# A change to a kernel

A Trainium2 kernel in Tile for eight cores. Each change is traced through the code before it is run; then its result is given, and at the end why.

## The inputs

From the reference program:

~~~python
D_MODEL = 1024
BATCH = 1
SEQ = 1024
DEPTH = 1
GRID_W = 64
N_HEADS = 8
HEAD_DIM = 64
ATTN_WIDTH = N_HEADS * HEAD_DIM
CONV_WIDTH = D_MODEL // 2
CONV_K = 3
WIN_ROWS_MAX = 8
WIN_COLS = 16
Q_COL_BLOCK = 16
KEY_COL_SPAN = 32
D_FF = 4 * D_MODEL
EPS = 1e-6
NEG_INF = -1e30
PROJ_SPLITS = [ATTN_WIDTH, ATTN_WIDTH, ATTN_WIDTH, CONV_WIDTH, CONV_WIDTH, CONV_WIDTH, D_MODEL]
PROJ_WIDTH = 3 * ATTN_WIDTH + 3 * CONV_WIDTH + 2 * D_MODEL
kernel_name = "hybrid_natten2d_shortconv_gated_encoder"
_drawn_inputs = setup_float32
def setup_float32(seed: int = 0) -> dict:
    key = jax.random.key(0)
    ks = jax.random.split(key, 16)
    f32 = jnp.float32
    def nrm(k, shape, scale):
        return jax.random.normal(k, shape, f32) * scale
    return {
        "x": nrm(ks[0], (BATCH, SEQ, D_MODEL), 1.0),
        "norm1_g": 1.0 + nrm(ks[1], (DEPTH, D_MODEL), 0.02),
        "w_in": nrm(ks[2], (DEPTH, D_MODEL, PROJ_WIDTH), D_MODEL ** -0.5),
        "q_norm_g": 1.0 + nrm(ks[3], (DEPTH, HEAD_DIM), 0.02),
        "k_norm_g": 1.0 + nrm(ks[4], (DEPTH, HEAD_DIM), 0.02),
        "rpb": nrm(ks[5], (DEPTH, N_HEADS, 2 * WIN_ROWS_MAX - 1, 2 * WIN_COLS - 1), 0.5),
        "conv_w": nrm(ks[6], (DEPTH, CONV_K, CONV_WIDTH), CONV_K ** -0.5),
        "w_attn_branch": nrm(ks[7], (DEPTH, ATTN_WIDTH, D_MODEL), ATTN_WIDTH ** -0.5),
        "w_conv_branch": nrm(ks[8], (DEPTH, CONV_WIDTH, D_MODEL), CONV_WIDTH ** -0.5),
        "w_o": nrm(ks[9], (DEPTH, D_MODEL, D_MODEL), D_MODEL ** -0.5),
        "norm2_g": 1.0 + nrm(ks[10], (DEPTH, D_MODEL), 0.02),
        "w_mlp_in": nrm(ks[11], (DEPTH, D_MODEL, D_FF), D_MODEL ** -0.5),
        "w_mlp_out": nrm(ks[12], (DEPTH, D_FF, D_MODEL), D_FF ** -0.5),
    }
def setup_float32(seed=0):
    import zlib
    import numpy as np
    out = dict(_drawn_inputs(seed))
    spreads = {}
    factors = {'norm1_g': 2.842, 'q_norm_g': 22.906, 'k_norm_g': 28.354, 'norm2_g': 12.19, 'rpb': 34.065}
    for name, (base, spread) in spreads.items():
        noise = np.random.default_rng([zlib.crc32(name.encode()), seed]).standard_normal(out[name].shape)
        drawn = base * np.exp(spread * noise) if base else spread * noise
        out[name] = __import__('jax').numpy.asarray(drawn.astype(out[name].dtype))
    for name, factor in factors.items():
        out[name] = (out[name] * factor).astype(out[name].dtype)
    return out
def setup_inputs():
    return {k: jnp.asarray(v).astype(jnp.bfloat16) for k, v in setup_float32(0).items()}
~~~

## The kernel

This version passes the check below.

~~~python
import contextlib
from concourse import bass, mybir
from concourse.libnrt import (
    PhysicalAddress,
    get_dma_mask_from_physical,
    logical_to_physical_core_id,
)
BF = mybir.dt.bfloat16
F32 = mybir.dt.float32
ALU = mybir.AluOpType
ACT = mybir.ActivationFunctionType
AX = mybir.AxisListType
PSUM = bass.MemoryType.PSUM
DRAM = bass.MemoryType.DRAM
GROUP = [list(range(8))]
ARMS = 256
EPS = 1e-6
NEG = -1e30
def input_shard_spec():
    eight = ("core_a", "core_b", "hbm")
    return {
        "x": (None, eight, None),
        "rpb": (None, eight, None, None),
        "conv_w": (None, None, eight),
        "w_mlp_in": (None, None, "hbm"),
        "w_mlp_out": (None, "hbm", None),
    }
def phys(arm, rank):
    lg = arm.logical - arm.logical % 8 + rank
    return logical_to_physical_core_id(lg, arm.node_id_4, trn_type="TRN2")
def bits(mask):
    return [e for e in range(16) if mask >> e & 1]
def kernel(tc, ins, outs):
    nc = tc.nc
    with contextlib.ExitStack() as es:
        build(tc, nc, ins, outs, es)
def build(tc, nc, ins, outs, es):
    x = ins["x"][0]
    w_in = ins["w_in"][0]
    out = outs[0][0]
    w_mi = ins["w_mlp_in"][0]
    w_mo = ins["w_mlp_out"][0]
    cst = es.enter_context(tc.tile_pool(name="cst", bufs=1))
    wts = es.enter_context(tc.tile_pool(name="wts", bufs=1))
    act = es.enter_context(tc.tile_pool(name="act", bufs=1))
    wrk = es.enter_context(tc.tile_pool(name="wrk", bufs=2))
    sml = es.enter_context(tc.tile_pool(name="sml", bufs=4))
    dram = es.enter_context(tc.tile_pool(name="scr", bufs=1, space=DRAM))
    ps = es.enter_context(tc.tile_pool(name="ps", bufs=8, space=PSUM))
    E = mybir.EngineType
    man = contextlib.ExitStack()
    man.enter_context(tc.manual_schedule(engines={E.PE, E.Activation, E.DVE, E.Pool, E.SP}))
    xall = act.tile([128, 2, 8, 512], BF, name="xall")
    msall3 = act.tile([128, 8, 2], F32, name="msall")
    msall = msall3[:, :, 0]
    rs = msall3[:, :, 1]
    oown = act.tile([128, 8, 64], BF, name="oown")
    yown = act.tile([128, 4, 128], BF, name="yown")
    npeer = act.tile([128, 8, 128], BF, name="npeer")
    prec = act.tile([128, 1024], BF, name="prec")
    chunks = ((0, 512), (512, 768), (768, 1024))
    gaths = []
    for i, (c0, c1) in enumerate(chunks):
        gath = act.tile([128, 8, c1 - c0], BF, name=f"gath{i}")
        gaths.append(gath)
    xo = cst.tile([128, 1024], BF, name="xo")
    nc.sync.dma_start(xo[:, 0:512], x[:, 0:512])
    nc.scalar.dma_start(xo[:, 512:1024], x[:, 512:1024])
    pr1 = cst.tile([8, 128], BF, name="pr1")
    prm = cst.tile([24, 128], BF, name="prm")
    prq = cst.tile([2, 128], BF, name="prq")
    rp = cst.tile([15, 128], BF, name="rp")
    warm = cst.tile([128, 512], BF, name="warm")
    nc.vector.memset(warm[:], 0.0)
    nc.vector.memset(rp[:], 0.0)
    nc.vector.memset(prq[:], 0.0)
    nc.vector.memset(prm[:], 0.0)
    warm1 = cst.tile([128, 1], BF, name="warm1")
    nc.vector.memset(warm1[:], 1.0)
    onesb = cst.tile([128, 128], BF, name="onesb")
    nc.vector.memset(onesb[:], 1.0)
    onesf = cst.tile([64, 128], F32, name="onesf")
    nc.vector.memset(onesf[:], 1.0)
    mhalf = cst.tile([128, 8], F32, name="mhalf")
    nc.vector.memset(mhalf[:], -0.5)
    tiny = cst.tile([128, 1], F32, name="tiny")
    nc.vector.memset(tiny[:], 0.0)
    pid_sp = nc.sync.partition_id()
    pid_act = nc.scalar.partition_id()
    wqkv = wts.tile([128, 8, 192], BF, name="wqkv")
    wcv = wts.tile([128, 8, 192], BF, name="wcv")
    src = w_in[:, 0:3072].rearrange("(k p) (s n) -> p k s n", p=128, s=6)
    for k in range(8):
        eng = nc.scalar if k % 2 == 0 else nc.sync
        pid = pid_act if k % 2 == 0 else pid_sp
        eng.dma_start(
            wqkv[:, k, :].rearrange("p (s j) -> p s j", s=3),
            src[:, k, 0:3, bass.ds(pid * 64, 64)],
        )
    dummy = cst.tile([128, 1], F32, name="dummy")
    nc.scalar.activation(dummy[:], tiny[:], ACT.Exp)
    nc.gpsimd.dma_start(pr1[:], ins["norm1_g"][0].rearrange("(k p) -> k p", p=128))
    nc.gpsimd.dma_start(prq[0:1, 0:64], ins["q_norm_g"][0:1])
    nc.gpsimd.dma_start(prq[1:2, 0:64], ins["k_norm_g"][0:1])
    idf = cst.tile([128, 128], F32, name="idf")
    nc.gpsimd.memset(idf[:], 0.0)
    nc.gpsimd.affine_select(out=idf[:], in_=idf[:], compare_op=ALU.not_equal, fill=1.0, base=0, pattern=[[-1, 128]], channel_multiplier=1)
    idb = cst.tile([128, 128], BF, name="idb")
    nc.vector.tensor_copy(idb[:], idf[:])
    nc.gpsimd.dma_start(rp[:, 48:79], ins["rpb"][0, 0])
    cc = es.enter_context(
        tc.collective(
            replica_groups=GROUP,
            shared_outs=[xall[:], msall3[:], oown[:], yown[:], npeer[:], prec[:]] + [g[:] for g in gaths],
            sems=10,
        )
    )
    wscr = dram.tile([15, 128], BF, name="wscr")
    nc.gpsimd.dma_start(wscr[:], rp[:])
    pw = ps.tile([128, 512], F32, name="ps")
    def keep_warm(n):
        for _ in range(n):
            nc.tensor.matmul(pw[:], warm[:, 0:128], warm[:], start=True, stop=True)
    keep_warm(6)
    pp0 = ps.tile([128, 8], BF, name="ps")
    nc.tensor.transpose(pp0[:], pr1[:], idb[0:8, 0:8])
    g1 = cst.tile([128, 8], F32, name="g1")
    nc.vector.tensor_copy(g1[:], pp0[:])
    xoT = act.tile([128, 8, 128], BF, name="xoT")
    pus = []
    for h in range(2):
        pu = ps.tile([128, 4, 128], BF, name="ps")
        for k in range(4):
            nc.tensor.transpose(pu[:, k, :], xo[:, (h * 4 + k) * 128 : (h * 4 + k + 1) * 128], idb[:])
        pus.append(pu)
    junk = cst.tile([128, 512], BF, name="junk")
    junk2 = cst.tile([128, 512], BF, name="junk2")
    ssa = cst.tile([128, 1], F32, name="ssa")
    ssb = cst.tile([128, 1], F32, name="ssb")
    msb = cst.tile([128, 1], F32, name="msb")
    mro = cst.tile([128, 2], F32, name="mro")
    rso = mro[:, 1:2]
    for h in range(2):
        nc.vector.tensor_copy(xoT[:, 4 * h : 4 * h + 4, :], pus[h][:])
    nc.scalar.activation(junk[:], xo[:, 512:1024], ACT.Square, accum_out=ssa[:])
    nc.vector.tensor_tensor_reduce(junk2[:], xo[:, 0:512], xo[:, 0:512], 1.0, 0.0, ALU.mult, ALU.add, ssb[:])
    nc.vector.tensor_scalar(msb[:], ssb[:], 1.0 / 1024, EPS, ALU.mult, ALU.add)
    def gather_half(h):
        inc = cc.remote_dma_broadcast_einops(
            xall[:, h], xoT[:, h * 4 : h * 4 + 4, :].rearrange("p k n -> p (k n)"), remote_sem=cc.sems[7 + h], repeat="R p f -> S p R f"
        )
        cc.wait_inc(cc.sems[7 + h], inc, acquire=[xall[:, h]])
    gather_half(0)
    flip = cst.tile([64, 128], BF, name="flip")
    nc.gpsimd.memset(flip[:], 0.0)
    nc.gpsimd.affine_select(out=flip[:].rearrange("p (a b) -> p a b", a=2), in_=flip[:].rearrange("p (a b) -> p a b", a=2), compare_op=ALU.not_equal, fill=1.0, base=-63, pattern=[[0, 2], [1, 64]], channel_multiplier=1)
    for k in range(5):
        nc.vector.tensor_scalar(wqkv[:, k, :], wqkv[:, k, :], g1[:, k : k + 1], None, ALU.mult)
    nc.vector.tensor_scalar(mro[:, 0:1], ssa[:], 1.0 / 1024, msb[:], ALU.mult, ALU.add)
    nc.gpsimd.tensor_tensor(rso, mro[:, 0:1], mhalf[:, 0:1], ALU.pow)
    inc = cc.remote_dma_broadcast_einops(msall3[:], mro[:], remote_sem=cc.sems[9], repeat="R p f -> S p R f")
    cc.wait_inc(cc.sems[9], inc, acquire=[msall3[:]])
    gather_half(1)
    msk = cst.tile([128, 64], F32, name="msk")
    mskb = cst.tile([128, 64], BF, name="mskb")
    sent = nc.gpsimd.memset(msk[:], 0.0).ins
    toep = cst.tile([64, 15, 64], BF, name="toep")
    wap = wscr[:]
    nc.gpsimd.dma_start(toep[:], bass.AP(wap.tensor, wap.offset, [[1, 64], [128, 15], [1, 64]]))
    for h in (0, 64):
        nc.gpsimd.affine_select(out=msk[h : h + 64, 0:48], in_=msk[h : h + 64, 0:48], compare_op=ALU.is_ge, fill=NEG, base=8, pattern=[[1, 48]], channel_multiplier=-1)
        nc.gpsimd.affine_select(out=msk[h : h + 64, 16:64], in_=msk[h : h + 64, 16:64], compare_op=ALU.is_ge, fill=NEG, base=7 - 16, pattern=[[-1, 48]], channel_multiplier=1)
    nc.gpsimd.dma_start(prm[18:21, 0:64], ins["conv_w"][0])
    nc.gpsimd.dma_start(prm[8:16, :], ins["norm2_g"][0].rearrange("(k p) -> k p", p=128))
    loads = []
    def wload(dst, srcap, after=None):
        ins_ = nc.sync.dma_start(dst, srcap).ins
        dep = after if after is not None else (loads[-3] if len(loads) >= 3 else None)
        if dep is not None:
            tc.add_manual_dep(ins_, dep.name, mybir.DependencyInfo(mybir.DependencyClass.Sync, mybir.DependencyReason.DATA))
        loads.append(ins_)
    for k in range(8):
        wload(
            wcv[:, k, :].rearrange("p (s j) -> p s j", s=3),
            src[:, k, 3:6, bass.ds(pid_sp * 64, 64)],
            after=sent,
        )
    wgt = wts.tile([128, 8, 2048], BF, name="wgt")
    gsrc = w_in[:, 3072:5120].rearrange("(k p) n -> p k n", p=128)
    wa = wts.tile([128, 4, 1024], BF, name="wa")
    wc = wts.tile([128, 4, 1024], BF, name="wc")
    wo = wts.tile([128, 8, 1024], BF, name="wo")
    wmi = wts.tile([128, 8, 2048], BF, name="wmi")
    for c in (0, 2, 1, 3):
        for h in range(2):
            f = c * 512 + h * 256
            wload(wgt[:, :, f : f + 256], gsrc[:, :, f : f + 256])
    for dst, nm in ((wc, "w_conv_branch"), (wa, "w_attn_branch")):
        bsrc = ins[nm][0].rearrange("(k p) n -> p k n", p=128)
        for h in range(2):
            wload(dst[:, 2 * h : 2 * h + 2, :], bsrc[:, 2 * h : 2 * h + 2, :])
    osrc = ins["w_o"][0].rearrange("(k p) n -> p k n", p=128)
    for h in range(4):
        wload(wo[:, 2 * h : 2 * h + 2, :], osrc[:, 2 * h : 2 * h + 2, :])
    misrc = w_mi.rearrange("(k p) n -> p k n", p=128)
    for h in range(8):
        wload(wmi[:, :, h * 256 : h * 256 + 256], misrc[:, :, h * 256 : h * 256 + 256])
    diag = cst.tile([128, 128], BF, name="diag")
    nc.vector.tensor_scalar(diag[:], idb[:], rso, None, ALU.mult)
    pq0 = ps.tile([128, 2], BF, name="ps")
    nc.tensor.transpose(pq0[:], prq[:], idb[0:2, 0:2])
    keep_warm(12)
    prb = ps.tile([128, 512], F32, name="ps")
    nc.tensor.matmul(prb[:, 0:128], onesb[:], diag[:], start=True, stop=True)
    rb = cst.tile([128, 128], F32, name="rb")
    nc.scalar.copy(rb[:], prb[:, 0:128])
    keep_warm(4)
    uT = act.tile([128, 8, 128], BF, name="uT")
    for k in range(8):
        nc.vector.scalar_tensor_tensor(uT[:, k, :], xoT[:, k, :], g1[:, k : k + 1], rb[:], ALU.mult, ALU.mult)
    pg = cst.tile([128, 24], F32, name="pg")
    g2 = pg[:, 8:16]
    cwf = pg[0:64, 18:21]
    gqk = cst.tile([64, 1], F32, name="gqk")
    grow = cst.tile([128, 64], F32, name="grow")
    gg = cst.tile([128, 2], F32, name="gg")
    nc.vector.tensor_copy(gg[:], pq0[:])
    nc.vector.scalar_tensor_tensor(gqk[:], gg[0:64, 0:1], 8.0, gg[0:64, 1:2], ALU.mult, ALU.mult)
    dg = cst.tile([64, 64], F32, name="dg")
    nc.vector.tensor_scalar(dg[:], idf[0:64, 0:64], gqk[:], None, ALU.mult)
    for k in range(5, 8):
        nc.vector.tensor_scalar(wqkv[:, k, :], wqkv[:, k, :], g1[:, k : k + 1], None, ALU.mult)
    def qk_gain():
        pq1 = ps.tile([128, 512], F32, name="ps")
        nc.tensor.matmul(pq1[:, 0:64], onesf[:], dg[:], start=True, stop=True)
        nc.scalar.copy(grow[:], pq1[:, 0:64])
    def small_vectors():
        pq0 = ps.tile([128, 24], BF, name="ps")
        nc.tensor.transpose(pq0[:], prm[:], idb[0:24, 0:24])
        nc.vector.tensor_copy(pg[:], pq0[:])
    rs2 = cst.tile([128, 8], F32, name="rs2")
    nc.vector.reciprocal(rs2[:], msall)
    em = cst.tile([128, 8], F32, name="em")
    nc.vector.tensor_scalar(em[:], msall, 64 * EPS, None, ALU.mult)
    btab = cst.tile([128, 16, 64], BF, name="btab")
    bint = cst.tile([128, 9, 64], BF, name="bint")
    def bias_table():
        nc.vector.tensor_copy(mskb[:], msk[:])
        nc.vector.memset(bint[0:64, 8, :], NEG)
        nc.vector.memset(bint[64:128, 0, :], NEG)
        for d0, dn in ((0, 8), (8, 7)):
            pt = ps.tile([128, 8, 64], F32, name="ps")
            nc.tensor.matmul(pt[:, 0:dn, :], flip[:], toep[:, d0 : d0 + dn, :], start=True, stop=False)
            nc.tensor.matmul(pt[:, 0:dn, :], idb[:], mskb[:].unsqueeze(1).to_broadcast([128, dn, 64]), start=False, stop=True)
            for h in (0, 1):
                sl = slice(64 * h, 64 * h + 64)
                nc.scalar.copy(btab[sl, d0 + h : d0 + h + dn, :], pt[sl, 0:dn, :])
    def bias_inner():
        nc.gpsimd.tensor_copy(bint[0:64, 0:8, :], btab[0:64, 3:11, :])
        nc.gpsimd.tensor_copy(bint[64:128, 1:9, :], btab[64:128, 4:12, :])
    vt = act.tile([128, 8, 64], BF, name="vt")
    qT = act.tile([64, 1024], BF, name="qT")
    kT = act.tile([64, 1024], BF, name="kT")
    zT = act.tile([64, 1026], BF, name="zT")
    cT = act.tile([64, 1024], BF, name="cT")
    nc.vector.memset(zT[:, 0:1], 0.0)
    nc.vector.memset(zT[:, 1025:1026], 0.0)
    hold = {}
    def xs(t, k):
        return xall[:, k // 4, t, (k % 4) * 128 : (k % 4 + 1) * 128]
    def qkv(t2, h):
        if h == 0:
            hold["j", t2] = ps.tile([128, 2, 256], F32, name="ps")
        pj = hold["j", t2]
        for i in range(2):
            for k in range(4 * h, 4 * h + 4):
                nc.tensor.matmul(pj[:, i, 0:192], xs(2 * t2 + i, k), wqkv[:, k, :], start=i == 0 and k == 0, stop=i == 1 and k == 7)
    def qkv_e(t2):
        pj = hold["j", t2]
        sq = wrk.tile([128, 2, 128], F32, name="sq")
        nc.scalar.activation(sq[:], pj[:, :, 0:128], ACT.Square)
        s2 = sml.tile([128, 4], F32, name="s2")
        nc.vector.tensor_reduce(s2[:], sq[:].rearrange("p i (a b) -> p (i a) b", a=2), axis=AX.X, op=ALU.add)
        m2 = sml.tile([128, 2, 2], F32, name="m2")
        nc.vector.tensor_tensor(
            m2[:],
            s2[:].rearrange("p (i a) -> p i a", a=2),
            em[:, 2 * t2 : 2 * t2 + 2].unsqueeze(2).to_broadcast([128, 2, 2]),
            ALU.add,
        )
        r2 = sml.tile([128, 4], F32, name="r2")
        nc.gpsimd.tensor_tensor(r2[:], m2[:].rearrange("p i a -> p (i a)"), mhalf[:, 0:4], ALU.pow)
        for i in range(2):
            t = 2 * t2 + i
            nc.scalar.mul(vt[:, t, :], pj[:, i, 128:192], rs[:, t : t + 1])
        hold["r", t2] = r2
    def qkv_e2(t2):
        pj = hold["j", t2]
        r2 = hold["r", t2]
        qk = wrk.tile([128, 2, 128], BF, name="qk", bufs=4)
        nc.vector.tensor_tensor(
            qk[:, :, 0:64],
            pj[:, :, 0:64],
            r2[:].rearrange("p (i a) -> p i a", a=2)[:, :, 0:1].to_broadcast([128, 2, 64]),
            ALU.mult,
        )
        for i in range(2):
            nc.vector.scalar_tensor_tensor(qk[:, i, 64:128], pj[:, i, 64:128], r2[:, 2 * i + 1 : 2 * i + 2], grow[:], ALU.mult, ALU.mult)
        hold["k", t2] = qk
    def qkv_t(t2):
        qk = hold["k", t2]
        ts = slice(t2 * 256, t2 * 256 + 256)
        pq = ps.tile([128, 2, 128], BF, name="ps")
        for i in range(2):
            nc.tensor.transpose(pq[:, i, :], qk[:, i, :], idb[:])
        nc.vector.tensor_copy(qT[:, ts], pq[0:64].rearrange("p a b -> p (a b)"))
        nc.vector.tensor_copy(kT[:, ts], pq[64:128].rearrange("p a b -> p (a b)"))
    def cv(t):
        pj = ps.tile([128, 512], F32, name="ps")
        for k in range(8):
            nc.tensor.matmul(pj[:, 0:192], xs(t, k), wcv[:, k, :], start=k == 0, stop=k == 7)
        hold["p", t] = pj
    def cv_e(t):
        pj = hold["p", t]
        cm = wrk.tile([128, 64], F32, name="cm", bufs=4)
        nc.scalar.mul(cm[:], pj[:, 64:128], rs2[:, t : t + 1])
        cz = wrk.tile([128, 128], BF, name="cz", bufs=4)
        nc.scalar.mul(cz[:, 0:64], pj[:, 0:64], rs[:, t : t + 1])
        hold["c", t] = cz, cm
    def cv_z(t):
        pj = hold["p", t]
        cz, cm = hold["c", t]
        nc.vector.tensor_tensor(cz[:, 64:128], pj[:, 128:192], cm[:], ALU.mult)
    def cv_t(t):
        cz, _ = hold["c", t]
        pz = ps.tile([128, 128], BF, name="ps")
        nc.tensor.transpose(pz[:], cz[:], idb[:])
        nc.scalar.copy(cT[:, t * 128 : (t + 1) * 128], pz[0:64, :])
        nc.scalar.copy(zT[:, 1 + t * 128 : 129 + t * 128], pz[64:128, :])
    osend = act.tile([128, 8, 64], BF, name="osend")
    att = {}
    def geom(p):
        r = 2 * p
        return r, 4 <= r <= 10, min(max(r - 4, 0), 8)
    def att_s(p):
        r, inner, s = geom(p)
        n = 576 if inner else 512
        q = qT[:, p * 128 : (p + 1) * 128]
        sb = wrk.tile([128, 576], F32, name="sb")
        pa = ps.tile([128, 512], F32, name="ps")
        nc.tensor.matmul(pa[:], q, kT[:, s * 64 : s * 64 + 512], start=True, stop=True)
        mx = sml.tile([128, 1], F32, name="mx")
        if inner:
            pb = ps.tile([128, 512], F32, name="ps")
            nc.tensor.matmul(pb[:, 0:64], q, kT[:, s * 64 + 512 : s * 64 + 576], start=True, stop=True)
            bias = bint[:].rearrange("p a b -> p (a b)")
            m0 = sml.tile([128, 1], F32, name="m0")
            nc.vector.tensor_tensor_reduce(sb[:, 0:512], pa[:], bias[:, 0:512], -1.0, 3.0e38, ALU.add, ALU.min, m0[:])
            nc.vector.tensor_tensor_reduce(sb[:, 512:576], pb[:, 0:64], bias[:, 512:576], -1.0, m0[:], ALU.add, ALU.min, mx[:])
        else:
            d0 = s - r + 7
            bias = btab[:, d0 : d0 + 8, :].rearrange("p a b -> p (a b)")
            nc.vector.tensor_tensor_reduce(sb[:, 0:512], pa[:], bias, -1.0, 3.0e38, ALU.add, ALU.min, mx[:])
        att[p] = sb, mx, n
    def att_e(p):
        sb, mx, n = att[p]
        pe = wrk.tile([128, 576], BF, name="pe")
        ls = sml.tile([128, 1], F32, name="ls")
        nc.scalar.activation(pe[:, 0:n], sb[:, 0:n], ACT.Exp, bias=mx[:], scale=-1.0, accum_out=ls[:])
        att[p] = (pe, ls)
    def att_t(p):
        r, inner, s = geom(p)
        pe, ls = att[p]
        pt = ps.tile([128, 5, 128], BF, name="ps")
        pT = wrk.tile([128, 5, 128], BF, name="pT")
        for b in range(4):
            nc.tensor.transpose(pt[:, b, :], pe[:, b * 128 : (b + 1) * 128], idb[:])
        if inner:
            nc.tensor.transpose(pt[0:64, 4, :], pe[:, 512:576], idb[:])
        nc.vector.tensor_copy(pT[:, 0:4, :], pt[:, 0:4, :])
        if inner:
            nc.vector.tensor_copy(pT[0:64, 4, :], pt[0:64, 4, :])
        rl = sml.tile([128, 1], F32, name="rl")
        nc.vector.reciprocal(rl[:], ls[:])
        att[p] = (pT, rl)
    def att_o(p):
        r, inner, s = geom(p)
        pT, rl = att[p]
        po = ps.tile([128, 512], F32, name="ps")
        for b in range(4):
            nc.tensor.matmul(po[:, 0:64], pT[:, b, :], vt[:, s // 2 + b, :], start=b == 0, stop=b == 3 and not inner)
        if inner:
            nc.tensor.matmul(po[:, 0:64], pT[0:64, 4, :], vt[0:64, s // 2 + 4, :], start=False, stop=True)
        nc.scalar.mul(osend[:, p, :], po[:, 0:64], rl[:])
    gt = act.tile([128, 16, 128], BF, name="gt")
    gps = {}
    def gate(i):
        grp = (0, 2, 1, 3)[i // 4]
        j = i % 4
        if j == 0:
            gps[0] = ps.tile([128, 4, 128], F32, name="ps")
        pg_ = gps[0]
        c = (grp * 4 + j) * 128
        for k in range(8):
            nc.tensor.matmul(pg_[:, j, :], wgt[:, k, c : c + 128], uT[:, k, :], start=k == 0, stop=k == 7)
        if j == 3:
            nc.scalar.activation(gt[:, grp * 4 : grp * 4 + 4, :], pg_[:], ACT.Tanh, scale=0.5)
    ysend = act.tile([64, 8, 128], BF, name="ysend")
    yf = ysend[:].rearrange("p a b -> p (a b)")
    def conv_steps(h):
        o, e = h * 512, h * 512 + 512
        ca = wrk.tile([64, 512], F32, name="ca")
        cb = wrk.tile([64, 512], F32, name="cb")
        return [
            lambda: nc.vector.tensor_scalar(ca[:], zT[:, o:e], cwf[:, 0:1], None, ALU.mult),
            lambda: nc.vector.scalar_tensor_tensor(cb[:], zT[:, o + 1 : e + 1], cwf[:, 1:2], ca[:], ALU.mult, ALU.add),
            lambda: nc.vector.scalar_tensor_tensor(ca[:], zT[:, o + 2 : e + 2], cwf[:, 2:3], cb[:], ALU.mult, ALU.add),
            lambda: nc.vector.tensor_tensor(yf[:, o:e], ca[:], cT[:, o:e], ALU.mult),
        ]
    def conv_pool(h):
        o, e = h * 512, h * 512 + 512
        ca = wrk.tile([64, 512], F32, name="ca")
        cb = wrk.tile([64, 512], F32, name="cb")
        cd = wrk.tile([64, 512], F32, name="cd", bufs=1)
        nc.gpsimd.tensor_scalar(ca[:], zT[:, o:e], cwf[:, 0:1], None, ALU.mult)
        nc.gpsimd.tensor_scalar(cb[:], zT[:, o + 1 : e + 1], cwf[:, 1:2], None, ALU.mult)
        nc.gpsimd.tensor_scalar(cd[:], zT[:, o + 2 : e + 2], cwf[:, 2:3], None, ALU.mult)
        nc.gpsimd.tensor_tensor(ca[:], ca[:], cb[:], ALU.add)
        nc.gpsimd.tensor_tensor(cb[:], ca[:], cd[:], ALU.add)
        nc.gpsimd.tensor_tensor(yf[:, o:e], cb[:], cT[:, o:e], ALU.mult)
    def wcv_scale(ks, on_act):
        for k in ks:
            if on_act:
                nc.scalar.mul(wcv[:, k, :], wcv[:, k, :], g1[:, k : k + 1])
            else:
                nc.vector.tensor_scalar(wcv[:, k, :], wcv[:, k, :], g1[:, k : k + 1], None, ALU.mult)
    for t2 in range(4):
        qkv(t2, 0)
    qk_gain()
    qkv(0, 1)
    wcv_scale((0, 1), False)
    qkv_e(0)
    qkv(1, 1)
    wcv_scale((2, 3), False)
    qkv_e(1)
    qkv(2, 1)
    wcv_scale((4, 5), False)
    qkv_e2(0)
    wcv_scale((6, 7), False)
    qkv_e(2)
    qkv(3, 1)
    qkv_e(3)
    qkv_e2(1)
    bias_table()
    cv(0)
    qkv_t(0)
    cv(1)
    qkv_t(1)
    cv_e(0)
    cv_z(0)
    qkv_e2(2)
    cv(2)
    cv_e(1)
    cv_z(1)
    bias_inner()
    gates_left = list(range(16))
    def fill(n):
        for _ in range(min(n, len(gates_left))):
            gate(gates_left.pop(0))
    steps = []
    for p in range(8):
        att_s(p)
        if p == 0:
            qkv_e2(3)
            small_vectors()
        t = p + 2
        if t < 8:
            cv_e(t)
        att_e(p)
        if p > 0:
            att_t(p - 1)
        if t < 8:
            cv_z(t)
        for f in steps[:2]:
            f()
        del steps[:2]
        if p < 2:
            qkv_t(p + 2)
        if p < 5:
            cv(p + 3)
            fill(1 if p > 0 else 0)
        else:
            fill(3)
        if p == 0:
            cv_t(0)
            cv_t(1)
        if t < 8:
            cv_t(t)
        if t == 4:
            conv_pool(0)
        if t == 7:
            steps = conv_steps(1)
        if p > 0:
            att_o(p - 1)
    fill(2)
    for f in steps:
        f()
    att_t(7)
    fill(1)
    att_o(7)
    fill(16)
    for arm in tc.SwitchCoreId([mybir.EngineType.Pool], n=ARMS):
        me = arm.logical % 8
        taken = 0
        transfers = []
        order = sorted(range(8), key=lambda d: len(bits(get_dma_mask_from_physical(arm.pa.phys, phys(arm, d)))))
        for d in order:
            free = bits(get_dma_mask_from_physical(arm.pa.phys, phys(arm, d)) & ~taken)[:2]
            mask = sum(1 << e for e in free)
            taken |= mask
            pa = PhysicalAddress.from_phys(phys(arm, d))
            transfers.append(
                bass.RemoteDMATransfer(
                    dma_engine_mask=mask,
                    src=bass.Src(ysend[:, d, :]),
                    dst=bass.Dst(yown[64 * (me % 2) : 64 * (me % 2) + 64, me // 2, :], rid=pa.rid, pnc=pa.pnc, write_sem=cc.sems[0].sem),
                )
            )
        cc.remote_dma_fused(transfers)
    cc.wait_inc(cc.sems[0], 16, acquire=[yown[:]])
    inc = cc.remote_dma_broadcast_einops(oown[:], osend[:], remote_sem=cc.sems[1], rearrange="R P S F -> S P R F")
    cc.wait_inc(cc.sems[1], inc, acquire=[oown[:]])
    tok = cst.tile([128, 1], F32, name="tok")
    sent2 = nc.gpsimd.memset(tok[:], 0.0).ins
    wmo = wts.tile([128, 16, 1024], BF, name="wgt")
    mosrc = w_mo.rearrange("(k p) n -> p k n", p=128)
    for c in range(8):
        wload(wmo[:, c * 2 : c * 2 + 2, :], mosrc[:, c * 2 : c * 2 + 2, :], after=sent2 if c < 3 else None)
    mg = act.tile([128, 8, 128], BF, name="ysend")
    mb = []
    for g in range(2):
        pyb = ps.tile([128, 4, 128], F32, name="ps")
        for j in range(4):
            c = (g * 4 + j) * 128
            for k in range(4):
                nc.tensor.matmul(pyb[:, j, :], wc[:, k, c : c + 128], yown[:, k, :], start=k == 0, stop=k == 3)
        m = wrk.tile([128, 4, 128], F32, name="ca")
        nc.vector.scalar_tensor_tensor(m[:], gt[:, 8 + g * 4 : 12 + g * 4, :], 1.0, pyb[:], ALU.add, ALU.mult)
        mb.append(m)
    oT = act.tile([128, 4, 128], BF, name="oT")
    pt = ps.tile([128, 8, 128], BF, name="ps")
    of = oown[:].rearrange("p a b -> p (a b)")
    for b in range(4):
        nc.tensor.transpose(pt[:, b, :], of[:, b * 128 : (b + 1) * 128], idb[:])
    nc.vector.tensor_copy(oT[:], pt[:, 0:4, :])
    for g in range(4):
        pya = ps.tile([128, 2, 128], F32, name="ps")
        for j in range(2):
            c = (g * 2 + j) * 128
            for k in range(4):
                nc.tensor.matmul(pya[:, j, :], wa[:, k, c : c + 128], oT[:, k, :], start=k == 0, stop=k == 3)
        ma = wrk.tile([128, 2, 128], F32, name="sq")
        nc.vector.scalar_tensor_tensor(ma[:], gt[:, g * 2 : g * 2 + 2, :], 1.0, pya[:], ALU.add, ALU.mult)
        nc.vector.tensor_tensor(mg[:, g * 2 : g * 2 + 2, :], ma[:], mb[g // 2][:, g % 2 * 2 : g % 2 * 2 + 2, :], ALU.add)
    x1 = act.tile([128, 8, 128], BF, name="qT")
    n1 = act.tile([128, 8, 128], BF, name="kT")
    sq1 = act.tile([128, 8, 128], BF, name="zT")
    def by_halves(banks, w, rhs):
        for half in range(2):
            for b, bank in enumerate(banks):
                for j in range(4):
                    c = (b * 4 + j) * 128
                    for k in range(4 * half, 4 * half + 4):
                        nc.tensor.matmul(bank[:, j, :], w[:, k, c : c + 128], rhs[:, k, :], start=j == 0 and k == 0, stop=j == 3 and k == 7)
    pos = []
    for g in range(2):
        po = ps.tile([128, 4, 128], F32, name="ps")
        pos.append(po)
    by_halves(pos, wo, mg)
    for g in range(2):
        gs = slice(g * 4, g * 4 + 4)
        nc.vector.scalar_tensor_tensor(x1[:, gs, :], pos[g][:], 0.5, xoT[:, gs, :], ALU.mult, ALU.add)
        for k in range(g * 4, g * 4 + 4):
            if k % 2:
                nc.scalar.mul(n1[:, k, :], x1[:, k, :], g2[:, k : k + 1])
            else:
                nc.vector.tensor_scalar(n1[:, k, :], x1[:, k, :], g2[:, k : k + 1], None, ALU.mult)
        nc.gpsimd.tensor_tensor(sq1[:, gs, :], x1[:, gs, :], x1[:, gs, :], ALU.mult)
    n_pair = 16
    for arm in tc.SwitchCoreId([mybir.EngineType.Pool], n=ARMS):
        me = arm.logical % 8
        pa = PhysicalAddress.from_phys(phys(arm, me ^ 1))
        mask = get_dma_mask_from_physical(arm.pa.phys, phys(arm, me ^ 1))
        assert len(bits(mask)) == n_pair
        cc.remote_dma(npeer[:], n1[:], remote_sem=cc.sems[2], pid=pa.pnc, routing_id=pa.rid, dma_engine_mask=mask)
    cc.wait_inc(cc.sems[2], n_pair, acquire=[npeer[:]])
    def relu2(ph, h, g):
        rl = wrk.tile([128, 4, 128], F32, name="sb")
        nc.vector.tensor_scalar(rl[:], ph[:], 0.0, None, ALU.max)
        nc.scalar.activation(h[:, g * 4 : g * 4 + 4, :], rl[:], ACT.Square)
    def mlp_in(n, h):
        phs = []
        for g in range(2):
            ph = ps.tile([128, 4, 128], F32, name="ps")
            phs.append(ph)
        by_halves(phs, wmi, n)
        for g in range(2):
            relu2(phs[g], h, g)
        for g in range(2, 4):
            ph = ps.tile([128, 4, 128], F32, name="ps")
            for j in range(4):
                c = (g * 4 + j) * 128
                for k in range(8):
                    nc.tensor.matmul(ph[:, j, :], wmi[:, k, c : c + 128], n[:, k, :], start=k == 0, stop=k == 7)
            relu2(ph, h, g)
    ho = wts.tile([128, 16, 128], BF, name="wa")
    hp = wts.tile([128, 16, 128], BF, name="wo")
    mlp_in(n1, ho)
    pm = ps.tile([128, 512], F32, name="ps")
    for k in range(8):
        nc.tensor.matmul(pm[:, 0:1], sq1[:, k, :], warm1[:], start=k == 0, stop=k == 7)
    msq = sml.tile([128, 1], F32, name="msq")
    nc.vector.tensor_scalar(msq[:], pm[:, 0:1], 1.0 / 1024, EPS, ALU.mult, ALU.add)
    rr = cst.tile([128, 1], F32, name="rr")
    nc.vector.reciprocal(rr[:], msq[:])
    px = ps.tile([128, 1024], BF, name="ps")
    for k in range(8):
        nc.tensor.transpose(px[:, k * 128 : (k + 1) * 128], x1[:, k, :], idb[:])
    x1t = cst.tile([128, 1024], BF, name="xo")
    nc.scalar.copy(x1t[:], px[:])
    mlp_in(npeer, hp)
    psend = act.tile([128, 1024], BF, name="cT")
    for c in range(2):
        pp = ps.tile([128, 512], F32, name="ps")
        for k in range(16):
            nc.tensor.matmul(pp[:], hp[:, k, :], wmo[:, k, c * 512 : (c + 1) * 512], start=k == 0, stop=k == 15)
        nc.scalar.copy(psend[:, c * 512 : (c + 1) * 512], pp[:])
    for arm in tc.SwitchCoreId([mybir.EngineType.Pool], n=ARMS):
        me = arm.logical % 8
        pa = PhysicalAddress.from_phys(phys(arm, me ^ 1))
        mask = get_dma_mask_from_physical(arm.pa.phys, phys(arm, me ^ 1))
        cc.remote_dma(prec[:], psend[:], remote_sem=cc.sems[3], pid=pa.pnc, routing_id=pa.rid, dma_engine_mask=mask)
    cc.wait_inc(cc.sems[3], n_pair, acquire=[prec[:]])
    rx = wts.tile([128, 1024], F32, name="wc")
    for c0, c1 in ((0, 512), (512, 1024)):
        nc.vector.scalar_tensor_tensor(rx[:, c0:c1], prec[:, c0:c1], rr[:], x1t[:, c0:c1], ALU.mult, ALU.add)
    root = pid_sp == 0
    man.close()
    es.enter_context(tc.manual_schedule(engines={E.PE, E.Activation, E.DVE, E.Pool}))
    stores = []
    for i, (c0, c1) in enumerate(chunks):
        pp = ps.tile([128, 512], F32, name="ps")
        for k in range(16):
            nc.tensor.matmul(pp[:, 0 : c1 - c0], ho[:, k, :], wmo[:, k, c0:c1], start=k == 0, stop=k == 15)
        gath = gaths[i]
        nc.vector.scalar_tensor_tensor(gath[:, 0, :], pp[:, 0 : c1 - c0], rr[:], rx[:, c0:c1], ALU.mult, ALU.add)
        sem = cc.sems[4 + i]
        for arm in tc.SwitchCoreId([mybir.EngineType.Pool], n=ARMS):
            me = arm.logical % 8
            if me:
                pa = PhysicalAddress.from_phys(phys(arm, 0))
                mask = get_dma_mask_from_physical(arm.pa.phys, phys(arm, 0))
                cc.remote_dma(gath[:, me, :], gath[:, 0, :], remote_sem=sem, pid=pa.pnc, routing_id=pa.rid, dma_engine_mask=mask)
            else:
                total = sum(len(bits(get_dma_mask_from_physical(phys(arm, r), arm.pa.phys))) for r in range(1, 8))
                cc.wait_inc(sem, total, acquire=[gath[:]])
        st = nc.sync.dma_start(out[:, c0:c1].rearrange("(r p) n -> p r n", p=128), gath[:], cond=root).ins
        for other in stores:
            tc.declare_no_dep(st, other, reason="other columns of the output")
        stores.append(st)
~~~

## The check

Each version is built for the chip and then run in the instruction-level simulator with its race detector on. The run must end, and the outputs must be finite and agree with the reference within bounds. A version can fail by a data race, a semaphore race, a deadlock, NaN or inf, wrong values, a read of memory that it has not written, or a refusal by the build. The simulator fills memory that was never written with NaN and refuses most reads of bytes that still belong to an earlier tile. Tile gives a tile its slot at its first write; tiles of one tag take their slots in the order in which the code first writes them, while other ready work may be reordered; a deadlock over slots is found when the kernel is built.

## Change 1, to the kernel above

~~~diff
--- before.py
+++ after.py
@@ -58,7 +58,7 @@
     yown = act.tile([128, 4, 128], BF, name="yown")
     npeer = act.tile([128, 8, 128], BF, name="npeer")
     prec = act.tile([128, 1024], BF, name="prec")
-    chunks = ((0, 512), (512, 768), (768, 1024))
+    chunks = ((0, 256), (256, 512), (512, 768), (768, 1024))
     gaths = []
     for i, (c0, c1) in enumerate(chunks):
         gath = act.tile([128, 8, c1 - c0], BF, name=f"gath{i}")
@@ -112,7 +112,7 @@
         tc.collective(
             replica_groups=GROUP,
             shared_outs=[xall[:], msall3[:], oown[:], yown[:], npeer[:], prec[:]] + [g[:] for g in gaths],
-            sems=10,
+            sems=13,
         )
     )
     wscr = dram.tile([15, 128], BF, name="wscr")
@@ -147,9 +147,9 @@
     nc.vector.tensor_scalar(msb[:], ssb[:], 1.0 / 1024, EPS, ALU.mult, ALU.add)
     def gather_half(h):
         inc = cc.remote_dma_broadcast_einops(
-            xall[:, h], xoT[:, h * 4 : h * 4 + 4, :].rearrange("p k n -> p (k n)"), remote_sem=cc.sems[7 + h], repeat="R p f -> S p R f"
+            xall[:, h], xoT[:, h * 4 : h * 4 + 4, :].rearrange("p k n -> p (k n)"), remote_sem=cc.sems[8 + h], repeat="R p f -> S p R f"
         )
-        cc.wait_inc(cc.sems[7 + h], inc, acquire=[xall[:, h]])
+        cc.wait_inc(cc.sems[8 + h], inc, acquire=[xall[:, h]])
     gather_half(0)
     flip = cst.tile([64, 128], BF, name="flip")
     nc.gpsimd.memset(flip[:], 0.0)
@@ -158,8 +158,8 @@
         nc.vector.tensor_scalar(wqkv[:, k, :], wqkv[:, k, :], g1[:, k : k + 1], None, ALU.mult)
     nc.vector.tensor_scalar(mro[:, 0:1], ssa[:], 1.0 / 1024, msb[:], ALU.mult, ALU.add)
     nc.gpsimd.tensor_tensor(rso, mro[:, 0:1], mhalf[:, 0:1], ALU.pow)
-    inc = cc.remote_dma_broadcast_einops(msall3[:], mro[:], remote_sem=cc.sems[9], repeat="R p f -> S p R f")
-    cc.wait_inc(cc.sems[9], inc, acquire=[msall3[:]])
+    inc = cc.remote_dma_broadcast_einops(msall3[:], mro[:], remote_sem=cc.sems[10], repeat="R p f -> S p R f")
+    cc.wait_inc(cc.sems[10], inc, acquire=[msall3[:]])
     gather_half(1)
     msk = cst.tile([128, 64], F32, name="msk")
     mskb = cst.tile([128, 64], BF, name="mskb")
@@ -175,7 +175,7 @@
     loads = []
     def wload(dst, srcap, after=None):
         ins_ = nc.sync.dma_start(dst, srcap).ins
-        dep = after if after is not None else (loads[-3] if len(loads) >= 3 else None)
+        dep = after if after is not None else (loads[-4] if len(loads) >= 4 else None)
         if dep is not None:
             tc.add_manual_dep(ins_, dep.name, mybir.DependencyInfo(mybir.DependencyClass.Sync, mybir.DependencyReason.DATA))
         loads.append(ins_)
@@ -191,20 +191,22 @@
     wc = wts.tile([128, 4, 1024], BF, name="wc")
     wo = wts.tile([128, 8, 1024], BF, name="wo")
     wmi = wts.tile([128, 8, 2048], BF, name="wmi")
-    for c in (0, 2, 1, 3):
+    for c in (2, 3, 0, 1):
         for h in range(2):
             f = c * 512 + h * 256
-            wload(wgt[:, :, f : f + 256], gsrc[:, :, f : f + 256])
+            for k in (0, 4):
+                wload(wgt[:, k : k + 4, f : f + 256], gsrc[:, k : k + 4, f : f + 256])
     for dst, nm in ((wc, "w_conv_branch"), (wa, "w_attn_branch")):
         bsrc = ins[nm][0].rearrange("(k p) n -> p k n", p=128)
-        for h in range(2):
-            wload(dst[:, 2 * h : 2 * h + 2, :], bsrc[:, 2 * h : 2 * h + 2, :])
+        for k in range(4):
+            wload(dst[:, k, :], bsrc[:, k, :])
     osrc = ins["w_o"][0].rearrange("(k p) n -> p k n", p=128)
-    for h in range(4):
-        wload(wo[:, 2 * h : 2 * h + 2, :], osrc[:, 2 * h : 2 * h + 2, :])
+    for k in range(8):
+        wload(wo[:, k, :], osrc[:, k, :])
     misrc = w_mi.rearrange("(k p) n -> p k n", p=128)
     for h in range(8):
-        wload(wmi[:, :, h * 256 : h * 256 + 256], misrc[:, :, h * 256 : h * 256 + 256])
+        for k in (0, 4):
+            wload(wmi[:, k : k + 4, h * 256 : h * 256 + 256], misrc[:, k : k + 4, h * 256 : h * 256 + 256])
     diag = cst.tile([128, 128], BF, name="diag")
     nc.vector.tensor_scalar(diag[:], idb[:], rso, None, ALU.mult)
     pq0 = ps.tile([128, 2], BF, name="ps")
@@ -238,16 +240,15 @@
         pq0 = ps.tile([128, 24], BF, name="ps")
         nc.tensor.transpose(pq0[:], prm[:], idb[0:24, 0:24])
         nc.vector.tensor_copy(pg[:], pq0[:])
+    btab = cst.tile([128, 16, 64], BF, name="btab")
+    bint = cst.tile([128, 9, 64], BF, name="bint")
+    nc.vector.memset(bint[0:64, 8, :], NEG)
+    nc.vector.memset(bint[64:128, 0, :], NEG)
     rs2 = cst.tile([128, 8], F32, name="rs2")
     nc.vector.reciprocal(rs2[:], msall)
     em = cst.tile([128, 8], F32, name="em")
     nc.vector.tensor_scalar(em[:], msall, 64 * EPS, None, ALU.mult)
-    btab = cst.tile([128, 16, 64], BF, name="btab")
-    bint = cst.tile([128, 9, 64], BF, name="bint")
     def bias_table():
-        nc.vector.tensor_copy(mskb[:], msk[:])
-        nc.vector.memset(bint[0:64, 8, :], NEG)
-        nc.vector.memset(bint[64:128, 0, :], NEG)
         for d0, dn in ((0, 8), (8, 7)):
             pt = ps.tile([128, 8, 64], F32, name="ps")
             nc.tensor.matmul(pt[:, 0:dn, :], flip[:], toep[:, d0 : d0 + dn, :], start=True, stop=False)
@@ -395,7 +396,7 @@
     gt = act.tile([128, 16, 128], BF, name="gt")
     gps = {}
     def gate(i):
-        grp = (0, 2, 1, 3)[i // 4]
+        grp = (2, 3, 0, 1)[i // 4]
         j = i % 4
         if j == 0:
             gps[0] = ps.tile([128, 4, 128], F32, name="ps")
@@ -407,27 +408,27 @@
             nc.scalar.activation(gt[:, grp * 4 : grp * 4 + 4, :], pg_[:], ACT.Tanh, scale=0.5)
     ysend = act.tile([64, 8, 128], BF, name="ysend")
     yf = ysend[:].rearrange("p a b -> p (a b)")
-    def conv_steps(h):
-        o, e = h * 512, h * 512 + 512
-        ca = wrk.tile([64, 512], F32, name="ca")
-        cb = wrk.tile([64, 512], F32, name="cb")
+    def conv_steps(o, e):
+        n = e - o
+        ca = wrk.tile([64, n], F32, name="da", bufs=1)
+        cb = wrk.tile([64, n], F32, name="db", bufs=1)
         return [
             lambda: nc.vector.tensor_scalar(ca[:], zT[:, o:e], cwf[:, 0:1], None, ALU.mult),
             lambda: nc.vector.scalar_tensor_tensor(cb[:], zT[:, o + 1 : e + 1], cwf[:, 1:2], ca[:], ALU.mult, ALU.add),
             lambda: nc.vector.scalar_tensor_tensor(ca[:], zT[:, o + 2 : e + 2], cwf[:, 2:3], cb[:], ALU.mult, ALU.add),
             lambda: nc.vector.tensor_tensor(yf[:, o:e], ca[:], cT[:, o:e], ALU.mult),
         ]
-    def conv_pool(h):
-        o, e = h * 512, h * 512 + 512
+    def conv_pool(o, e):
+        n = e - o
         ca = wrk.tile([64, 512], F32, name="ca")
-        cb = wrk.tile([64, 512], F32, name="cb")
+        cb = wrk.tile([64, 512], F32, name="cb", bufs=1)
         cd = wrk.tile([64, 512], F32, name="cd", bufs=1)
-        nc.gpsimd.tensor_scalar(ca[:], zT[:, o:e], cwf[:, 0:1], None, ALU.mult)
-        nc.gpsimd.tensor_scalar(cb[:], zT[:, o + 1 : e + 1], cwf[:, 1:2], None, ALU.mult)
-        nc.gpsimd.tensor_scalar(cd[:], zT[:, o + 2 : e + 2], cwf[:, 2:3], None, ALU.mult)
-        nc.gpsimd.tensor_tensor(ca[:], ca[:], cb[:], ALU.add)
-        nc.gpsimd.tensor_tensor(cb[:], ca[:], cd[:], ALU.add)
-        nc.gpsimd.tensor_tensor(yf[:, o:e], cb[:], cT[:, o:e], ALU.mult)
+        nc.gpsimd.tensor_scalar(ca[:, 0:n], zT[:, o:e], cwf[:, 0:1], None, ALU.mult)
+        nc.gpsimd.tensor_scalar(cb[:, 0:n], zT[:, o + 1 : e + 1], cwf[:, 1:2], None, ALU.mult)
+        nc.gpsimd.tensor_scalar(cd[:, 0:n], zT[:, o + 2 : e + 2], cwf[:, 2:3], None, ALU.mult)
+        nc.gpsimd.tensor_tensor(ca[:, 0:n], ca[:, 0:n], cb[:, 0:n], ALU.add)
+        nc.gpsimd.tensor_tensor(cb[:, 0:n], ca[:, 0:n], cd[:, 0:n], ALU.add)
+        nc.gpsimd.tensor_tensor(yf[:, o:e], cb[:, 0:n], cT[:, o:e], ALU.mult)
     def wcv_scale(ks, on_act):
         for k in ks:
             if on_act:
@@ -446,6 +447,7 @@
     qkv(2, 1)
     wcv_scale((4, 5), False)
     qkv_e2(0)
+    nc.vector.tensor_copy(mskb[:], msk[:])
     wcv_scale((6, 7), False)
     qkv_e(2)
     qkv(3, 1)
@@ -467,75 +469,78 @@
     def fill(n):
         for _ in range(min(n, len(gates_left))):
             gate(gates_left.pop(0))
+    def send_y():
+        for arm in tc.SwitchCoreId([mybir.EngineType.Pool], n=ARMS):
+            me = arm.logical % 8
+            taken = 0
+            transfers = []
+            order = sorted(range(8), key=lambda d: len(bits(get_dma_mask_from_physical(arm.pa.phys, phys(arm, d)))))
+            for d in order:
+                free = bits(get_dma_mask_from_physical(arm.pa.phys, phys(arm, d)) & ~taken)[:2]
+                mask = sum(1 << e for e in free)
+                taken |= mask
+                pa = PhysicalAddress.from_phys(phys(arm, d))
+                transfers.append(
+                    bass.RemoteDMATransfer(
+                        dma_engine_mask=mask,
+                        src=bass.Src(ysend[:, d, :]),
+                        dst=bass.Dst(yown[64 * (me % 2) : 64 * (me % 2) + 64, me // 2, :], rid=pa.rid, pnc=pa.pnc, write_sem=cc.sems[0].sem),
+                    )
+                )
+            cc.remote_dma_fused(transfers, local_sem=cc.sems[11])
+        cc.wait_inc(cc.sems[0], 16, acquire=[yown[:]])
+    cvs = {0: (3,), 1: (4, 5), 2: (6,), 3: (7,)}
+    evs = {0: (2,), 1: (3,), 2: (4, 5), 3: (6,), 4: (7,)}
+    fills = (0, 0, 1, 2, 2, 3, 3, 2)
     steps = []
     for p in range(8):
         att_s(p)
         if p == 0:
             qkv_e2(3)
             small_vectors()
-        t = p + 2
-        if t < 8:
+        for t in evs.get(p, ()):
             cv_e(t)
         att_e(p)
         if p > 0:
             att_t(p - 1)
-        if t < 8:
+        for t in evs.get(p, ()):
             cv_z(t)
-        for f in steps[:2]:
+        for f in steps:
             f()
-        del steps[:2]
+        steps = []
+        if p == 5:
+            send_y()
         if p < 2:
             qkv_t(p + 2)
-        if p < 5:
-            cv(p + 3)
-            fill(1 if p > 0 else 0)
-        else:
-            fill(3)
+        for t in cvs.get(p, ()):
+            cv(t)
+        fill(fills[p])
         if p == 0:
             cv_t(0)
             cv_t(1)
-        if t < 8:
+        for t in evs.get(p, ()):
             cv_t(t)
-        if t == 4:
-            conv_pool(0)
-        if t == 7:
-            steps = conv_steps(1)
+        if p == 2:
+            conv_pool(0, 512)
+        if p == 3:
+            conv_pool(512, 768)
+        if p == 4:
+            steps = conv_steps(768, 1024)
         if p > 0:
             att_o(p - 1)
-    fill(2)
-    for f in steps:
-        f()
+    fill(1)
     att_t(7)
     fill(1)
     att_o(7)
-    fill(16)
-    for arm in tc.SwitchCoreId([mybir.EngineType.Pool], n=ARMS):
-        me = arm.logical % 8
-        taken = 0
-        transfers = []
-        order = sorted(range(8), key=lambda d: len(bits(get_dma_mask_from_physical(arm.pa.phys, phys(arm, d)))))
-        for d in order:
-            free = bits(get_dma_mask_from_physical(arm.pa.phys, phys(arm, d)) & ~taken)[:2]
-            mask = sum(1 << e for e in free)
-            taken |= mask
-            pa = PhysicalAddress.from_phys(phys(arm, d))
-            transfers.append(
-                bass.RemoteDMATransfer(
-                    dma_engine_mask=mask,
-                    src=bass.Src(ysend[:, d, :]),
-                    dst=bass.Dst(yown[64 * (me % 2) : 64 * (me % 2) + 64, me // 2, :], rid=pa.rid, pnc=pa.pnc, write_sem=cc.sems[0].sem),
-                )
-            )
-        cc.remote_dma_fused(transfers)
-    cc.wait_inc(cc.sems[0], 16, acquire=[yown[:]])
     inc = cc.remote_dma_broadcast_einops(oown[:], osend[:], remote_sem=cc.sems[1], rearrange="R P S F -> S P R F")
     cc.wait_inc(cc.sems[1], inc, acquire=[oown[:]])
+    cc.wait_inc(cc.sems[11], 16, acquire_for_writing=[ysend[:]], block_collective=True)
     tok = cst.tile([128, 1], F32, name="tok")
     sent2 = nc.gpsimd.memset(tok[:], 0.0).ins
     wmo = wts.tile([128, 16, 1024], BF, name="wgt")
     mosrc = w_mo.rearrange("(k p) n -> p k n", p=128)
-    for c in range(8):
-        wload(wmo[:, c * 2 : c * 2 + 2, :], mosrc[:, c * 2 : c * 2 + 2, :], after=sent2 if c < 3 else None)
+    for k in range(16):
+        wload(wmo[:, k, :], mosrc[:, k, :], after=sent2 if k < 4 else None)
     mg = act.tile([128, 8, 128], BF, name="ysend")
     mb = []
     for g in range(2):
@@ -547,6 +552,7 @@
         m = wrk.tile([128, 4, 128], F32, name="ca")
         nc.vector.scalar_tensor_tensor(m[:], gt[:, 8 + g * 4 : 12 + g * 4, :], 1.0, pyb[:], ALU.add, ALU.mult)
         mb.append(m)
+    fill(16)
     oT = act.tile([128, 4, 128], BF, name="oT")
     pt = ps.tile([128, 8, 128], BF, name="ps")
     of = oown[:].rearrange("p a b -> p (a b)")
@@ -660,7 +666,9 @@
             if me:
                 pa = PhysicalAddress.from_phys(phys(arm, 0))
                 mask = get_dma_mask_from_physical(arm.pa.phys, phys(arm, 0))
-                cc.remote_dma(gath[:, me, :], gath[:, 0, :], remote_sem=sem, pid=pa.pnc, routing_id=pa.rid, dma_engine_mask=mask)
+                cc.remote_dma(gath[:, me, :], gath[:, 0, :], remote_sem=sem, pid=pa.pnc, routing_id=pa.rid, dma_engine_mask=mask, local_sem=cc.sems[12])
+                if i == len(chunks) - 1:
+                    cc.wait_inc(cc.sems[12], len(chunks) * len(bits(mask)), acquire_for_writing=[g[:] for g in gaths], block_collective=True)
             else:
                 total = sum(len(bits(get_dma_mask_from_physical(phys(arm, r), arm.pa.phys))) for r in range(1, 8))
                 cc.wait_inc(sem, total, acquire=[gath[:]])
~~~

### Trace

1. The hunks in order.
   - `chunks` goes from 3 to 4, so there are four `gath` tiles.
   - `sems=13`; `gather_half` moves to 8 and 9, and the statistics to 10.
   - `wload` chains on `loads[-4]`.
   - Weight loads are cut finer, and the `wgt` order becomes (2, 3, 0, 1).
   - The `bint` memsets and the `mskb` copy move earlier.
   - `gate` uses group order (2, 3, 0, 1).
   - `conv_steps` and `conv_pool` take column ranges; tags `da` and `db` are new, and `cb` has one slot.
   - `send_y` moves to p == 5 with `local_sem=cc.sems[11]`; a wait on 11 comes after the `oown` exchange.
   - The `cvs`, `evs` and `fills` tables replace the arithmetic.
   - `wmo` loads come in 16 pieces, and `fill(16)` moves after the `pyb` loop.
   - The final sends take `local_sem=cc.sems[12]`, with one wait on the last chunk.

2. Semaphore indices. `sem = cc.sems[4 + i]` with i = 0..3 uses 4, 5, 6, 7. The others are 0 (y), 1 (o), 2, 3, 8, 9, 10, 11 and 12. That is thirteen distinct indices. Nothing still uses the old 7 for `xall` or 9 for `msall3`, so no overlap.

3. Columns. The chunks cover 0..1024 in four runs of 256. Each `gath` is [128, 8, 256], 4 KiB per partition and 16 KiB in all, as before (8 + 4 + 4). `rx[:, c0:c1]` stays inside the tile, and `pp[:, 0:256]` fits a bank.

4. Load pieces. For `wgt`, c = 2, h = 0 gives f = 1024, with k = 0..3 and then 4..7; the last is c = 1, h = 1, f = 768. Every column and k is written once. `wa` and `wc` have k 0..3, `wo` 0..7, `wmo` 0..15, and `wmi` 8 × 2 pieces. The dependency on `loads[-4]` always names an earlier SP load, and the first eight name `sent`. For `wmo`, k = 4 names k = 0's load. All edges point backwards.

5. Gate order. For i = 0, grp = 2 reads columns 1024 onward and fills `gt[:, 8:12]`; i = 4 gives grp 3, and i = 12 gives grp 1. The consumers `gt[:, 8 + g * 4 : 12 + g * 4]` need groups 2 and 3, now the first eight gates. `pya` reads groups 0 and 1.

6. Is every gate issued? `fills` sums to 0+0+1+2+2+3+3+2 = 13, and two `fill(1)` calls make 15, gates 0..14. The last `fill(16)` issues gate 15: grp 1, j = 3, which finishes the bank and runs the Tanh before `pya` reads `gt`. Complete.

7. Gate 15 reads `wgt` at columns 896..1024 after the code has written `wmo`, whose name is also "wgt" in a one-buffer pool. Does the `wmo` load overwrite `wgt`, or stall for ever? The release of `wgt` depends on all its accessors, gate 15 among them, so `wmo` gets its slot only after gate 15. SP holds at the first `wmo` load. Before gate 15, PE needs the `pyb` matmuls, which read `wc` (loaded earlier on SP) and `yown` (awaited on Pool at p == 5). Gate 15 needs its own open bank, `uT` and `wgt`. The `pyb` banks drain through DVE into `m`, whose two "ca" slots were last used by `conv_pool`. None of these needs a `wmo` piece or a later SP instruction, so there is no cycle. This rests on the order being held per engine, so that PE can go on while SP waits. Without that, the build would find a slot deadlock; the internals of `manual_schedule` are left out of the code.

8. The `cvs` and `evs` tables. cv(0..2) precede the loop.
   - p = 0: evaluate 2, issue 3.
   - p = 1: evaluate 3, issue 4 and 5.
   - p = 2: evaluate 4 and 5, issue 6.
   - p = 3: evaluate 6, issue 7.
   - p = 4: evaluate 7.
   Each `hold["p", t]` exists before `cv_e(t)`, and all eight tiles reach `cv_t`. `cz` and `cm` have four slots; at most three are live (0, 1, 2 at p = 0).

9. PSUM slots as p = 2 starts: tiles 4 and 5 stay open into p = 2, `att_s(2)` takes `pa` and `pb`, and `po` and `pz` of p = 1 may be draining, about six of eight. The gate bank opens later in p = 2, when 4 and 5 are being read by `cv_e` and `cv_z`. Those reads on ACT and DVE come after only the `att_s(2)` reductions, the DVE work of `att_t(1)` and earlier work, whose matmuls and transposes PE issued already. From p = 3 on there is one open gate bank and at most one `cv` bank. No PE allocation waits on later PE work.

10. Convolution ranges. `conv_pool(0, 512)` at p = 2 reads zT up to column 513, which is token 512 in t = 4, transposed in that same p just before. `conv_pool(512, 768)` at p = 3 reads column 769, token 768, t = 6, written at p = 3. `conv_steps(768, 1024)` is made at p = 4 after `cv_t(7)` and runs at p = 5; it reads through column 1025, the memset zero. Together they write `yf` 0..1024. `cwf` comes from `small_vectors` at p = 0.

11. Tags. `cb` gives up 2 KiB, and `da` plus `db`, [64, 256] fp32 each, take 1 + 1 KiB. The second `conv_pool` reuses `cb` and `cd` after the first's accesses, in Pool order with Tile's dependencies. `da` and `db` are used once.

12. `send_y` at p = 5. The four step lambdas precede it, and all `ysend` writes come earlier in the code, so the DMA's source is ordered after them. Pool then blocks on `wait_inc(cc.sems[0], 16)`. Does that hold up anything peers need? The attention loop has no Pool work left, and every core sends before it waits. Eight senders with two engines each give 16.

13. `sems[11]`: one core's eight transfers use two engines each, 16 completions, and the wait asks 16. The `acquire_for_writing=[ysend[:]]` precedes `mg`, which reuses the "ysend" slot. The lines that define the increment per engine are left out; the receiver's count of 16 fits one per engine.

14. `sems[12]`: each non-root sends four times with one mask, so `len(chunks) * len(bits(mask))` is the full sum. The Trainium skill's page on DMA warns that a partial count on a shared semaphore proves nothing; here only the full total is awaited. The root neither increments nor waits on it. No `gath` byte is rewritten after its send.

15. Early `mskb` copy and `bint` memsets. `msk` is written on Pool before the copy in the code, so Tile orders it. The memset regions, [0:64, 8] and [64:128, 0], are disjoint from the `bias_inner` blocks. NEG is finite in bf16, and every `bint` byte is written before p = 2 reads it.

16. Weighing. No certain fault was found. The riskiest new access is gate 15's late read of `wgt`; the release that waits for all accessors closes it, with PE free to proceed. The lesser risks are the unseen counts of `local_sem` and the effect of `block_collective` inside an arm; if either misbehaved, a hang could show. The forecast is a pass.

Verdict before the run: it passes the check (chance of passing: 71 in 100).

### Result

The version passed the check.

## Why change 1 passed

A near version read memory that it had not written, or went out of bounds:

~~~text
concourse.bass_interp.WorkerFailure: Worker process crashed during simulation: 1 (exit code 1), 2 (exit code 1), 3 (exit code 1), 4 (exit code 1), 5 (exit code 1), 6 (exit code 1), 8 (exit code 1)
Worker 1 raised RuntimeError: Attempt to read data for sbuf tensor gt_371 (id: 67) accessed memory that's uninitialized
(The other workers' errors are in this exception's `raised`, and on stderr.)
~~~

From that version to this one:

~~~diff
--- before.py
+++ after.py
@@ -192,5 +192,5 @@
     wo = wts.tile([128, 8, 1024], BF, name="wo")
     wmi = wts.tile([128, 8, 2048], BF, name="wmi")
-    for c in (0, 2, 1, 3):
+    for c in (2, 3, 0, 1):
         for h in range(2):
             f = c * 512 + h * 256
@@ -397,5 +397,5 @@
     gps = {}
     def gate(i):
-        grp = (0, 2, 1, 3)[i // 4]
+        grp = (2, 3, 0, 1)[i // 4]
         j = i % 4
         if j == 0:
~~~

Code order decides this, together with the check's rule that bytes never written may not be read. `fills` sums to 13 and the two `fill(1)` calls make 15, so gates 0 to 14 are issued before the `pyb` loop and gate 15 only by `fill(16)` after it. Each group's Tanh into `gt` runs only at `j == 3`, so the group taken last has no `gt` bytes until gate 15.

With `grp = (2, 3, 0, 1)[i // 4]` the last group is 1, `gt[:, 4:8]`. The `pyb` loop reads `gt[:, 8 + g * 4 : 12 + g * 4, :]`, groups 2 and 3, complete after gates 0 to 7. Group 1 is read only by the `pya` loop, which follows `fill(16)`.

The near version has `(0, 2, 1, 3)`. Its last group is 3, so the g = 1 trip reads `gt[:, 12:16]` before its Tanh is issued. The message names `gt_371` as uninitialized. It gives no instruction, but the only other reader of `gt` is the `pya` loop, which follows `fill(16)`, and the g = 0 trip reads group 2, complete after gate 7, so this is the read. The changed load order of `wgt` only matches the use order.

The kernel before the change had the near order but issued all sixteen gates before this loop.

On a chip. No chip run of this version is shown, and a pass in the simulator leaves that open.

The trace in hindsight. The forecast was right. Steps 5 and 6 decided it: groups 2 and 3 are the first eight gates, and gate 15 comes between the `pyb` and `pya` loops. Step 12 is false at "Pool then blocks on `wait_inc(cc.sems[0], 16)`": without `block_collective=True` the call executes nothing and holds no engine; later accesses of `yown` wait. Step 7 is false in the same way at "awaited on Pool at p == 5". Step 14, at "The root neither increments nor waits on it", leaves out the join of the arms, which pads the root's count on `sems[12]` up to the largest arm's, and the end of the kernel, which waits for every announced count. None of these changes the finding. Steps 7 and 13 rested on left-out lines, `manual_schedule` and the `local_sem` increment. The pass settles, for the check, that gate 15's late read of `wgt` makes no slot deadlock and that the waits on `sems[11]` and `sems[12]` end.

To carry over. When the last piece of a grouped computation is moved past a consumer, count the pieces issued before that consumer and check which group the issue order leaves unfinished, since the result is written only at the group's last piece.
